# A change to a kernel

A Trainium2 kernel in raw Bass. Each change is traced through the code before it is run; then its result is given, and at the end why.

## The inputs

From the reference program:

~~~python
D_MODEL = 1024
BATCH = 1
SEQ = 1024
DEPTH = 1
CHUNK = 64
Q_BLOCK = 128
EPS = 1e-6
POOL_WIDTH = D_MODEL // 4
POOL_WINDOWS = (2, 4, 8, 16)
POOL_GROUPS = len(POOL_WINDOWS)
POOL_GROUP = POOL_WIDTH // POOL_GROUPS
GLA_WIDTH = D_MODEL // 4
GLA_HEADS = 4
GLA_HEAD_DIM = GLA_WIDTH // GLA_HEADS
GLA_GATE_RANK = 16
GLA_TAU = 16.0
FOX_WIDTH = D_MODEL - POOL_WIDTH - GLA_WIDTH
FOX_HEAD_DIM = 64
FOX_HEADS = FOX_WIDTH // FOX_HEAD_DIM
D_FF = ((-(-8 * D_MODEL // 3)) + 255) // 256 * 256
IN_SIZES = (POOL_WIDTH,
            GLA_WIDTH, GLA_WIDTH, GLA_WIDTH, GLA_WIDTH,
            GLA_GATE_RANK,
            FOX_WIDTH, FOX_WIDTH, FOX_WIDTH,
            FOX_HEADS)
IN_WIDTH = sum(IN_SIZES)
CTX_LEN = 256
GRID_W = 64
N_MIXERS = 3
N_ATTN = (DEPTH + 2) // N_MIXERS
N_FNET = (DEPTH + 1) // N_MIXERS
N_RWKV = DEPTH // N_MIXERS
NORM_EPS = 1e-6
DA_HEADS = 8
DA_HEAD_DIM = D_MODEL // DA_HEADS // 2
ROPE_BASE = 10000.0
SUBLN_EPS = 1e-5
FN_GROUPS = 8
def setup_inputs(seed=0):
    out = dict(first_inputs(seed))
    for name, value in second_inputs(seed + 1).items():
        if name != "x":
            out[name + "_2"] = value
    return out
def setup_inputs(seed=0):
    import zlib
    import numpy as np
    out = dict(_drawn_inputs(seed))
    spreads = {}
    factors = {'ln1': 3.414,
     'b_a': 3.943,
     'gla_gn': 8.0,
     'ln2': 4.226,
     'ln_f': 2.736,
     'ctx_2': 4.021,
     'c_ctx_2': 2.996,
     'norm_gain_2': 8.0,
     'ada_b_2': 3.912,
     'final_gain_2': 7.858,
     'da_lam_q_2': 8.0,
     'da_lam_k_2': 8.0,
     'da_subln_gain_2': 22.206}
    for name, (base, spread) in spreads.items():
        noise = np.random.default_rng([zlib.crc32(name.encode()), seed]).standard_normal(out[name].shape)
        drawn = base * np.exp(spread * noise) if base else spread * noise
        out[name] = jnp.asarray(drawn.astype(out[name].dtype))
    for name, factor in factors.items():
        out[name] = (out[name] * factor).astype(out[name].dtype)
    return out
~~~

## The kernel

This version passes the check below. Parts that the changes do not touch are left out, as marked.

~~~python
import math
from collections import namedtuple
from contextlib import ExitStack
import numpy as np
import concourse.bass as bass
from concourse import mybir
F32 = mybir.dt.float32
F32R = mybir.dt.float32r
U32 = mybir.dt.uint32
ACT = mybir.ActivationFunctionType
ALU = mybir.AluOpType
AX = mybir.AxisListType
P = 128
D = 1024
KT = D // P
SEQ = 1024
NT = SEQ // P
HALF = SEQ // 2
CTX = 256
NKEY = SEQ + CTX
# ... lines 21 to 23 left out
D_FF = 2816
ADA_TILES = 3 * D // P
FT = D_FF // P
CHUNK = 64
NCH = SEQ // CHUNK
EPS = 1e-6
# ... lines 30 to 48 left out
class Core:
    def __init__(self, nc, ctx, dram):
        self.nc, self.ctx, self.d, self.sems = nc, ctx, dram, []
# ... lines 52 to 55 left out
        at = nc.sbuf_base
# ... lines 57 to 65 left out
        self.psum = ctx.enter_context(nc.psum_tensor("psum", [P, 8 * 512], F32))
        self.ps = [self.psum[:, i * 512:(i + 1) * 512] for i in range(8)]
    def sb(self, name, shape, dt):
        return self.ctx.enter_context(self.nc.sbuf_tensor(name, shape, dt))
# ... lines 70 to 76 left out
class Phase:
    def __init__(self, core, name):
        self.core, self.name, self.stack = core, name, ExitStack()
# ... lines 80 to 84 left out
    def sb(self, name, shape, dt):
        return self.stack.enter_context(self.core.nc.sbuf_tensor(f"{self.name}_{name}", shape, dt))
# ... lines 87 to 89 left out
    def __init__(self, ph, core, bufs, last, pieces, raws=2):
# ... lines 91 to 93 left out
        self.core, self.bufs, self.last, self.pieces = core, bufs, last, pieces
        self.loaded = [ph.sem(f"w_loaded{b}") for b in range(2)]
        self.hi = [ph.sem(f"w_hi{b}") for b in range(2)]
        self.lo = [ph.sem(f"w_lo{b}") for b in range(2)]
# ... lines 98 to 117 left out
        before = [x for x in range(c) if self.bufs[x] == b]
# ... lines 119 to 123 left out
    def round_hi(self, act, i, c):
        b = self.bufs[c]
        act.wait_ge(self.loaded[b], self.nth(i, c) * 16 + 16)
        if not self.in_place:
            self.wait_free(act, i, c)
        act.activation(self.core.wh[:, b, :], self.raw[:, self.raw_of[b], :], ACT.Copy).then_inc(self.hi[b], 1)
# ... lines 130 to 148 left out
        last = pe.matmul(out, wl, rh, start=False, stop=(k == KT - 1))
# ... lines 150 to 154 left out
    def done(self, i, p):
        return (i + 1) * self.pieces + p + 1
# ... lines 157 to 162 left out
        self.rows = [slice(z * DH, (z + 1) * DH) for z in range(2)]
# ... lines 164 to 190 left out
    def __init__(self, ph, core, y, hi, lo, groups, width, gain, bias=None, first_bank=0, slots=None, tmp=None):
        self.core, self.y, self.hi_t, self.lo_t = core, y, hi, lo
        self.groups, self.width, self.gain, self.bias = groups, width, gain, bias
        self.bank, self.slots = (lambda n: core.ps[first_bank + n % 4]), slots or groups * width
        self.ready = ph.sem("y_ready")
        self.turned = ph.sem("h_turned")
        self.hi = ph.sem("h_hi")
        self.lo = ph.sem("h_lo")
        self.tmp_done = ph.sem("h_tmp")
        self.tmp = tmp if tmp is not None else ph.sb("h_tmp", [P, 2, width * P], F32) if bias else None
    def pe(self, pe, g, ks=range(KT)):
        if 0 in ks:
            pe.wait_ge(self.ready, g + 1)
        for k in ks:
            n = g * KT + k
            if n >= 4:
                pe.wait_ge(self.lo, n - 3)
            for t in range(self.width):
                last = pe.transpose(self.bank(n)[:, t * P:(t + 1) * P],
                                    self.y[:, (g * self.width + t) % self.slots, k * P:(k + 1) * P], self.core.ident[:, :])
            last.then_inc(self.turned, 1)
    def act(self, act, g):
        w = self.width * P
        for k in range(KT):
            n = g * KT + k
            act.wait_ge(self.turned, n + 1)
            act.activation(self.hi_t[:, k, g * w:(g + 1) * w], self.bank(n)[:, 0:w], ACT.Identity,
                           scale=self.gain(k), bias=self.bias(k) if self.bias else 0.0).then_inc(self.hi, 1)
# ... lines 219 to 238 left out
        self.core = core
        self.loaded = [ph.sem(f"w_loaded{b}") for b in range(2)]
        self.hi = [ph.sem(f"w_hi{b}") for b in range(2)]
        self.lo = [ph.sem(f"w_lo{b}") for b in range(2)]
# ... lines 243 to 245 left out
    def pair(self, i, c, first=False):
        b, use = ((0, i * 2 + 4), (1, i + 5), (0, i * 2 + 5))[c]
# ... lines 248 to 250 left out
    def done(self, i, p):
        return i * self.PAIR_PIECES + self.FRONT_PIECES + p + 1
# ... lines 253 to 255 left out
        b, use, free = tile
# ... lines 257 to 259 left out
    def round_hi(self, act, tile):
        b, use, _ = tile
        act.wait_ge(self.loaded[b], use * 16 + 16)
        act.activation(self.core.wh[:, b, :], self.core.wraw[:, b, :], ACT.Copy).then_inc(self.hi[b], 1)
    def subtract_lo(self, pool, tile):
        b, use, _ = tile
# ... lines 266 to 269 left out
        b, use, _ = tile
# ... lines 271 to 277 left out
        last = pe.matmul(out, wl, rh, start=False, stop=(k == KT - 1))
        if k == KT - 1:
            last.then_inc(self.piece_done, 1)
def mixers(core, mix, mix_at, gates):
    nc, d, ps = core.nc, core.d, core.ps
    PAIRS, UNITS = 4, 16
    SLOTS, PIECE_BANK, O_BANK, FIRST_BANKS = 32, 7, 6, (6, 7)
# ... lines 285 to 296 left out
        v = [ph.sb(n, [P, NT, P], F32R) for n in ("v_hi", "v_lo")]
# ... lines 298 to 314 left out
        kc = pa.sb("kc", [P, 34], F32)
# ... lines 316 to 318 left out
        over = lambda name, shape, at, dt=F32: nc.alloc_sbuf_tensor_at(name, shape, dt, offset=at)
# ... lines 320 to 329 left out
        v1 = over("gla_v_second", [P, SEQ], pt_at)
# ... lines 331 to 353 left out
        ws = MixerWeights(ph, core)
# ... lines 355 to 469 left out
                pool.sem_inc(s["scaled"], 2)
# ... lines 471 to 554 left out
                def stage(n, p, bank=PIECE_BANK):
                    act.wait_ge(ws.piece_done, ws.done(n, p))
                    act.activation(st[:, p // 2, half(p)], ps[bank][:, :], ACT.Copy).then_inc(s["staged"], 1)
# ... lines 558 to 564 left out
                def v_hi(n, j):
                    act.wait_ge(s["v_turned"], 2 * n + j + 1)
                    act.activation(v[0][:, 4 * j:4 * j + 4, :], ps[PIECE_BANK][:, :].rearrange("p (t m) -> p t m", t=4),
                                   ACT.Copy).then_inc(s["v_hi"], 1)
# ... lines 569 to 708 left out
                def inverse(g):
                    c = slice(4 * g, 4 * g + 4)
                    dve.wait_ge(s_ss, 2 * g + 2)
                    dve.tensor_scalar(ss[:, c], ss[:, c], 1.0 / D, EPS, ALU.mult, ALU.add).then_inc(s_ms, 1)
                    dve.wait_ge(s_rt, g + 1)
                    dve.reciprocal(ss[:, c], ss[:, c]).then_inc(s_inv, 1)
# ... lines 715 to 795 left out
                def v_lo(n, j):
                    dve.wait_ge(s["v_hi"], 2 * n + j + 1)
                    dve.tensor_tensor(v[1][:, 4 * j:4 * j + 4, :], ps[PIECE_BANK][:, :].rearrange("p (t m) -> p t m", t=4),
                                      v[0][:, 4 * j:4 * j + 4, :].bitcast(F32), ALU.subtract).then_inc(s["v_done"], 1)
# ... lines 800 to 1017 left out
                def turn_v(n, j):
                    if j == 0:
                        pe.wait_ge(s["staged"], 6 * n + 6)
                    else:
                        pe.wait_ge(s["v_done"], 2 * n + 1)
                    for t in range(4):
                        at = (4 * j + t) * P
                        last = pe.transpose(ps[PIECE_BANK][:, t * P:(t + 1) * P], st[:, 2, at:at + P], core.ident[:, :])
                    last.then_inc(s["v_turned"], 1)
# ... lines 1027 to 1136 left out
class RowProjection:
    def __init__(self, ph, core, feat, w_src, raw, wh, wl):
        self.core, self.feat, self.w_src, self.raw, self.wh, self.wl = core, feat, w_src, raw, wh, wl
        self.loaded = [ph.sem(f"row_loaded{b}") for b in range(2)]
        self.fhi, self.flo, self.whi, self.wlo = (ph.sem(n) for n in ("feat_hi", "feat_lo", "row_hi", "row_lo"))
        self.mm, self.read = ph.sem("tile_mm"), ph.sem("tile_read")
# ... lines 1143 to 1147 left out
    def act(self, act, feat_ready):
        for k in range(KT):
            feat_ready(act, k)
            act.activation(self.core.hh[:, k, :], self.feat[:, k, :], ACT.Copy).then_inc(self.fhi, 1)
            act.wait_ge(self.loaded[k % 2], 16 * (k // 2) + 16)
            act.activation(self.wh[:, k, :], self.raw[:, k % 2, :], ACT.Copy).then_inc(self.whi, 1)
# ... lines 1154 to 1158 left out
    def dve(self, dve):
        for k in range(KT):
            dve.wait_ge(self.fhi, k + 1)
            dve.tensor_tensor(self.core.hl[:, k, :], self.feat[:, k, :], self.core.hh[:, k, :].bitcast(F32),
                              ALU.subtract).then_inc(self.flo, 1)
# ... lines 1164 to 1182 left out
    def banks(self, t):
# ... lines 1184 to 1187 left out
        self.core, self.rows, self.hi_t, self.lo_t, self.tmp, self.gain, self.bias = core, rows, hi, lo, tmp, gain, bias
        self.ready, self.turned, self.hi, self.lo, self.whole_act, self.whole_dve = (
            ph.sem(n) for n in ("t_ready", "t_turned", "t_hi", "t_lo", "t_whole_act", "t_whole_dve"))
    def bank(self, n):
        return self.core.ps[n % 4][:, :]
    def pe(self, pe, g, k):
        n = g * KT + k
        if k == 0:
            pe.wait_ge(self.ready, g + 1)
        if n >= 4:
            pe.wait_ge(self.lo, n - 3)
        for t in range(4):
            last = pe.transpose(self.bank(n)[:, t * P:(t + 1) * P], self.rows[:, t, k * P:(k + 1) * P], self.core.ident[:, :])
        last.then_inc(self.turned, 1)
    def act(self, act, g, k):
        n = g * KT + k
        act.wait_ge(self.turned, n + 1)
        act.activation(self.hi_t[:, k, g * HALF:(g + 1) * HALF], self.bank(n), ACT.Identity,
                       scale=self.gain(k), bias=self.bias(k)).then_inc(self.hi, 1)
        if k in self.ON_ACT:
            if n >= 2:
                act.wait_ge(self.lo, n - 1)
            act.activation(self.tmp[:, n % 2, :], self.bank(n), ACT.Identity, scale=self.gain(k), bias=self.bias(k))\
               .then_inc(self.whole_act, 1)
# ... lines 1212 to 1226 left out
SecondHalf = namedtuple("SecondHalf", "sync pool act dve pe turn add scaled squares means roots inverse normalised whole "
                        "s_t s_add s_ss s_x3 s_st3 s_hc s_gate_st mm wlo ahi alo raw_at hc x3_row")
def second_half(core, ph, pg, pd, mix, mix_at, hid, hid_at):
# ... lines 1230 to 1236 stand in the diff
    ssc = pg.sb("ctx_ss", [P, 2], F32)
    ss2 = pd.sb("ss", [P, 2, NT], F32)
# ... lines 1239 to 1243 left out
    ctx = over("ctx_rows", [P, 2, D], hid_at + 20 * row)
# ... lines 1245 to 1252 left out
    a_hi = over("down_a_hi", [P, 2, HALF], mix_at + 6 * row, F32R)
    a_lo = over("down_a_lo", [P, 2, HALF], mix_at + 7 * row, F32R)
    lnf = over("down_ln_f", [P, D], core.hl_at + 7 * row)
# ... lines 1256 to 1263 stand in the diff
    s_st = [ph.sem(f"x1_stored{g}") for g in range(2)]
    s_ss, s_ms, s_rt, s_inv = (ph.sem(n) for n in ("squares", "means", "roots", "inverse"))
    tr = Transposes(ph, core, yn, core.hh, core.hl, NT, 1, lambda k: core.cols[:, C_LN2 + k:C_LN2 + k + 1],
                    first_bank=4, slots=2)
    ws = Weights(pg, core, [0, 1], [1, 3], 4, raws=0)
# ... lines 1269 to 1271 left out
    s_cx, s_css, s_cms, s_crt, s_crec, s_cy, s_ct, s_chi, s_ctmp, s_clo, s_hc_st, s_hc = (
        pg.sem(f"ctx_{n}") for n in ("loaded", "squares", "means", "roots", "inverse", "rows", "turned", "hi", "whole", "lo",
# ... lines 1274 to 1277 left out
    whi, wlo, ahi, alo, mm = (pd.sem(n) for n in ("w_hi", "w_lo", "act_hi", "act_lo", "mm"))
# ... lines 1279 to 1281 left out
    s_t, s_sum = pd.sem("scaled"), pd.sem("summed")
    s_x3, s_st3 = pd.sem("x3_ready"), pd.sem("x3_stored")
    rows = lambda t: y0[:, t, :] if t < 4 else hid[:, t - 4, :]
# ... lines 1285 to 1288 left out
    tiles = lambda g: range(4 * g, 4 * g + 4)
    nothing = lambda _: None
    def rounds(eng, g, body, stages=()):
        first = len(stages) if g else 1
        for i in range(first):
            body(i, i == 0, False)
            if g:
                stages[i](eng)
        with eng.Fori(first, FT // 2 - 1) as i:
            body(i, False, False)
        body(FT // 2 - 1, False, True)
    def sync_program(sync):
# ... lines 1301 to 1320 left out
        def tile(i):
            load_weights(i + 2)
            load_ada(i + 1 + EXTRA)
# ... lines 1324 to 1341 left out
        for g in range(2):
            def body(i, first, last):
# ... lines 1344 to 1351 left out
            def store_gate(_):
# ... lines 1353 to 1355 left out
            def load_x1(_):
                sync.wait_ge(ahi, FT + 4)
                sync.wait_ge(alo, FT + 4)
                for t in tiles(1):
                    sync.dma_start(rows(t), d["x1"][t, :, :]).then_inc(s_x1[t], 16)
            def store_x3(_):
# ... lines 1362 to 1368 stand in the diff
        load_x(0)
# ... lines 1370 to 1383 left out
        for g in range(2):
            def body(i, first, last):
                for b in range(2):
# ... lines 1387 to 1406 stand in the diff
        act.activation(sq[:, :], rows(t), ACT.Square, accum_out=ss2[:, j, t:t + 1]).then_inc(s_ss2, 1)
    def roots(act, g):
        act.wait_ge(s_ms2, g + 1)
        act.activation(ss2[:, :, 4 * g:4 * g + 4], ss2[:, :, 4 * g:4 * g + 4], ACT.Sqrt, scale=1.0 / D).then_inc(s_rt2, 1)
    def act_program(act):
# ... lines 1412 to 1421 left out
        def silu(i, p, done):
            act.wait_ge(ws.piece_done, done)
            act.activation(hid[:, i, p * HALF:(p + 1) * HALF], ps[p][:, :], ACT.Silu).then_inc(s_silu, 1)
# ... lines 1425 to 1428 left out
        def tile(i):
            for c in range(2):
# ... lines 1431 to 1472 stand in the diff
        dve.wait_ge(s_x1[t], 16)
        dve.tensor_tensor(rows(t), core.psum[:, (t % 4) * 1024:(t % 4 + 1) * 1024], rows(t), ALU.add).then_inc(s_add, 1)
    def scaled(dve, t):
        if t % 4 == 0:
            dve.wait_ge(s_row, 16)
        dve.wait_ge(s_ss2, t + 1 if t < 4 else SECOND_SQUARES[t])
        dve.tensor_tensor(rows(t), rows(t), lnf[:, :], ALU.mult).then_inc(s_t, 1)
    SECOND_SQUARES = {4: 9, 5: 10, 6: 12, 7: 14}
    def means(dve, g):
        c = slice(4 * g, 4 * g + 4)
        dve.wait_ge(s_ss2, 8 * g + 8)
        dve.tensor_scalar(ss2[:, 0, c], ss2[:, 0, c], EPS * D, None, ALU.add).then_inc(s_mean, 1)
        dve.wait_ge(s_mean, g + 1)
        dve.scalar_tensor_tensor(ss2[:, 1, c], ss2[:, 0, c], EPS, ss2[:, 1, c], ALU.mult, ALU.add).then_inc(s_ms2, 1)
    def inverse(dve, g):
        c = slice(4 * g, 4 * g + 4)
        dve.wait_ge(s_rt2, g + 1)
        dve.reciprocal(ss2[:, :, c], ss2[:, :, c]).then_inc(s_rec, 1)
    def normalised(dve, g):
        if g:
            dve.wait_ge(turn.turned, KT)
        else:
            dve.wait_ge(s_x3, 4)
        dve.wait_ge(s_rec, g + 1)
        for t in tiles(g):
            last = dve.tensor_scalar(y0[:, t % 4, :], rows(t), ss2[:, 1, t:t + 1], None, ALU.mult)
        last.then_inc(turn.ready, 1)
    def ctx_bank(k):
        return ps[4 + k // 2][:, (k % 2) * CTX:(k % 2 + 1) * CTX]
    def dve_program(dve):
# ... lines 1503 to 1526 left out
        def gated(i, p, done):
            dve.wait_ge(s_silu, 2 * i + p + 3)
# ... lines 1529 to 1538 stand in the diff
        for i in range(EXTRA + 1):
            modulate(i)
        def tile(i):
            for p in range(2):
# ... lines 1543 to 1549 stand in the diff
            last = dve.tensor_tensor(core.mods[:, 0:16, j], core.mods[:, 0:16, j], core.cols[:, C_ADA:C_ADA + 16], ALU.add)
        step(last)
        for j in range(2):
# ... lines 1553 to 1566 stand in the diff
            dve.wait_ge(s_chi, 2 * (k // 2) + 2)
            if k >= 2:
                dve.wait_ge(s_clo, k - 1)
            dve.tensor_scalar(ctx_tmp[:, k % 2, :], ctx_bank(k), core.mods[:, 8 + k, 1:2], core.mods[:, k, 1:2],
                              ALU.mult, ALU.add).then_inc(s_ctmp, 1)
            dve.wait_ge(s_ctmp, k + 1)
            dve.tensor_tensor(hc_made[1][:, k, :], ctx_tmp[:, k % 2, :], hc_made[0][:, k, :].bitcast(F32),
                              ALU.subtract).then_inc(s_clo, 1)
# ... lines 1575 to 1583 left out
        dve.tensor_tensor(core.mods[:, 16:24, 0], core.mods[:, 16:24, 0], core.cols[:, C_ADA + 16:C_ADA + 24], ALU.add)\
           .then_inc(s_gate, 1)
        for g in range(2):
# ... lines 1587 to 1602 stand in the diff
        first, second = range(0, 4), range(4, KT)
# ... lines 1604 to 1630 left out
        def tile(i):
            for p in range(4):
                if p % 2 == 0:
                    ws.wait_tile(pe, i + 1, p // 2)
                pe.wait_ge(s_silu if p < 2 else s_prod, (i + 1) * 2 + p % 2 + 1)
                piece(i + 1, p)
        with pe.Fori(0, CTX_AT + 1) as i:
            tile(i)
        pe.wait_ge(s_cy, 1)
# ... lines 1640 to 1644 left out
        with pe.Fori(CTX_AT + 1, FT - 1) as i:
            tile(i)
# ... lines 1647 to 1655 stand in the diff
        for g in range(2):
            def body(i, first, last):
                if g and last:
                    for t in range(4):
# ... lines 1660 to 1663 left out
                        for b in range(2):
                            if t == 0:
                                pe.wait_ge(wlo, 2 * FT + b + 1)
                                pe.wait_ge(alo, 2 * FT + b - 1)
                            done = products(g, t, b, False, True)
                        done.then_inc(s_sum, 1)
                    return
                for b in range(2):
# ... lines 1672 to 1674 left out
                    for t in (0, 2, 3, 1) if first and b == 0 and g == 0 else range(4):
# ... lines 1676 to 1679 left out
                        done = products(g, t, b, first and b == 0, last)
# ... lines 1681 to 1690 left out
        self.rows = [slice(z * DH, (z + 1) * DH) for z in range(2)]
# ... lines 1692 to 1711 left out
class HeadWeights:
    BUF = {"q": 0, "k": 1, "z": 0, "v": 1}
    SOURCE = {"q": 0, "k": 1, "v": 2, "z": 3}
    PIECES, FIRST = 10, 3
    def __init__(self, ph, core):
        self.core = core
        self.loaded = [ph.sem(f"w_loaded{b}") for b in range(2)]
        self.hi = [ph.sem(f"w_hi{b}") for b in range(2)]
        self.lo = [ph.sem(f"w_lo{b}") for b in range(2)]
# ... lines 1721 to 1723 left out
    def done(self, h, p):
        return h * self.PIECES + self.FIRST + p + 1
# ... lines 1726 to 1732 left out
    def round_hi(self, act, h, c):
        b = self.BUF[c]
        act.wait_ge(self.loaded[b], self.nth(h, c) * 16 + 16)
        act.activation(self.core.wh[:, b, :], self.core.wraw[:, b, :], ACT.Copy).then_inc(self.hi[b], 1)
# ... lines 1737 to 1750 left out
        last = pe.matmul(out, wl, rh, start=False, stop=(k == KT - 1))
        if k == KT - 1:
            last.then_inc(self.piece_done, 1)
def differential_attention(core, ph, mix_at, lead):
    nc, d, ps, hc = core.nc, core.d, core.ps, lead.hc
    STEPS = 2 * NKT
    TILE = "qqkkkzz"
    FROM = (0, 1, 1, 0, 2, 0, 1)
    BANK = (1, 2, 1, 2, 1, 6, 7)
    V_FROM, V_BANK = (2, 0, 1), (6, 7, 6)
    CONTEXT = 2
    TURN_BANK, O_BANK, SS_BANK, VT_BANK = (7, 6, 5), (0, 3), (4, 7), (4, 2, 6)
# ... lines 1763 to 1779 left out
    if True:
        pr = place("probs", [P, 8, NKEY], 0)
        pt = [place(n, [P, 2, HALF], at, F32R) for n, at in (("pt_hi", 40), ("pt_lo", 44))]
        vT = place("v_features", [P, NKEY], 64)
# ... lines 1784 to 1798 left out
        first_hi, first_lo = (nc.alloc_sbuf_tensor_at(f"diff_first_k_{n}", [P, D], F32R, offset=lead.raw_at + 4 * D * j)
                              for j, n in enumerate(("hi", "lo")))
        first_raw = nc.alloc_sbuf_tensor_at("diff_first_k_whole", [P, D], F32, offset=lead.raw_at + 4 * D)
# ... lines 1802 to 1811 stand in the diff
                return ps[bank][:, :]
            return ps[bank][:, 0:CTX]
        names = ("rope cos_term shuffled sin_term rotated qk_hi qk_done v_copied z_copied z_done v_turned v_hi v_done "
                 "score0 score1 max0 max1 prob0 prob1 rsum nl comb scaled pt_turned pt_hi pt_lo pv_done o_copied ss_done ln "
                 "rstd o_step o_ready o_stored")
        s = {n: ph.sem(n) for n in names.split()}
# ... lines 1818 to 1829 left out
        with nc.Block() as block:
            @block.sync
            def _(sync):
# ... lines 1833 to 1899 left out
            def _(pool):
# ... lines 1901 to 1921 left out
                pool.sem_inc(s["scaled"], 2)
# ... lines 1923 to 1925 left out
                pool.tensor_tensor(first_lo[:, :], first_raw[:, :], first_hi[:, :].bitcast(F32), ALU.subtract)\
                    .then_inc(s_first_lo, 1)
# ... lines 1928 to 1934 stand in the diff
# ... lines 1935 to 1937 left out
            def _(act):
# ... lines 1939 to 1943 left out
                def qk_hi(h, j, z):
                    if j < 4:
                        act.wait_ge(s["rotated"], 4 * h + j + 1)
                    else:
                        act.wait_ge(ws.piece_done, ws.done(h, 4))
# ... lines 1949 to 1955 left out
                def v_copy(h, j, again=True):
                    n, at = CTX if V_FROM[j] == CONTEXT else HALF, V_FROM[j] * HALF
                    act.wait_ge(ws.piece_done, ws.v_done(h, j))
# ... lines 1959 to 1968 stand in the diff
                    v_hi(h, j)
                def output(h, g):
                    act.wait_ge(s["pv_done"], STEPS * h + NKT * (g + 1) + TURNS)
                    act.wait_ge(s["o_step"], 2 * h + g + 1)
                    act.activation(ob[:, :], ps[O_BANK[g]][:, :], ACT.Copy).then_inc(s["o_copied"], 1)
# ... lines 1974 to 2066 left out
                def first_split(name):
                    c, part, _ = FIRST[name]
# ... lines 2069 to 2081 left out
                ws.round_hi(act, 0, "q")
                sums(4, 0, 1)
# ... lines 2084 to 2091 stand in the diff
                act.sem_inc(ws.loaded[1], 16)
# ... lines 2093 to 2120 stand in the diff
                square(HEADS2 - 1, 1)
                rstd(HEADS2 - 1, 1)
            @block.vector
            def _(dve):
# ... lines 2125 to 2130 left out
                def terms(h, j):
# ... lines 2132 to 2136 left out
                    dve.stream_shuffle(rsn[:, :], ps[BANK[j]][:, :], swap).then_inc(s["shuffled"], 1)
                def rotated(h, j):
                    dve.wait_ge(s["cos_term"], 4 * h + j + 1)
                    dve.wait_ge(s["sin_term"], 4 * h + j + 1)
                    dve.tensor_tensor(rc[:, :], rc[:, :], rsn[:, :], ALU.add).then_inc(s["rotated"], 1)
                def qk_lo(h, j, z):
# ... lines 2143 to 2146 left out
                        last = qk.rest_k(dve, rc, z, FROM[j] * HALF, HALF)
# ... lines 2148 to 2157 stand in the diff
                    dve.tensor_reduce(nm[:, qb % 2, z:z + 1], core.psum[:, 1536 * z:1536 * z + NKEY], AX.X, ALU.max,
                                      negate=True).then_inc(s[f"max{z}"], 1)
                def ratios(h, qb):
# ... lines 2161 to 2164 left out
                    dve.wait_ge(s["scaled"], u + 1)
                    dve.reciprocal(rr[:, b, :], rs[:, b, :]).then_inc(s["rsum"], 1)
# ... lines 2167 to 2222 left out
                def first_terms(name):
                    n = ROTATED.index(name)
                    dve.wait_ge(s["rope"], FIRST_ROPE[name])
                    dve.wait_ge(ws.piece_done, first_done[name])
                    if n:
                        dve.wait_ge(s["qk_done"], 2 * SPLIT.index(ROTATED[n - 1]) + 2)
                    dve.tensor_tensor(rc[:, :], first_bank(name), rope[:, 0, :], ALU.mult).then_inc(s["cos_term"], 1)
                    dve.stream_shuffle(rsn[:, :], first_bank(name), swap).then_inc(s["shuffled"], 1)
                def first_rest(name):
                    c, part, _ = FIRST[name]
                    for z in range(2):
# ... lines 2234 to 2240 left out
                        last.then_inc(s["qk_done"], 1)
                rows = lead.turn
                lead.add(dve, 4)
                lead.add(dve, 5)
                lead.scaled(dve, 4)
# ... lines 2246 to 2259 stand in the diff
                first_terms("q0")
                lead.means(dve, 1)
# ... lines 2262 to 2282 stand in the diff
            def _(pe):
# ... lines 2284 to 2286 left out
                def contract(h, p, k):
                    c, ctx = TILE[p], FROM[p] == CONTEXT
                    if k == 0:
# ... lines 2290 to 2293 left out
                        elif p < 5:
                            pe.wait_ge(s["shuffled"], 4 * h + p - 1)
                        elif p == 5:
                            pe.wait_ge(s["v_done"], 3 * h + 3)
                        else:
                            pe.wait_ge(s["ln"], 2 * h + 1)
                    hi, lo = (hc[0], hc[1]) if ctx else (core.hh, core.hl)
                    n, at = (CTX, 0) if ctx else (HALF, FROM[p] * HALF)
                    ws.contract(pe, c, ps[BANK[p]][:, 0:n], hi, lo, at, n, k)
                def contract_v(h, j, k):
                    ctx = V_FROM[j] == CONTEXT
                    if k == 0:
                        if j == 0:
                            ws.wait_tile(pe, h, "v")
                        if j == 2:
                            pe.wait_ge(s["v_copied"], 3 * h + 1)
                        else:
                            pe.wait_ge(s["z_copied"], 2 * h + j - 1)
# ... lines 2312 to 2329 stand in the diff
                        n = min(HALF, NKEY - a)
                        out = core.psum[:, 1536 * z + a:1536 * z + a + n]
                        last = qk.multiply(pe, out, z, slice(qb * P, (qb + 1) * P), slice(a, a + n))
                    last.then_inc(s[f"score{z}"], 1)
                def turn(h, n, more):
                    g, kt = n // NKT, n % NKT
                    if kt == 0:
                        pe.wait_ge(s["scaled"], h * 8 + 4 * g + 6)
                    if n == 0 and more:
                        pe.wait_ge(s["v_copied"], 3 * h + 6)
# ... lines 2340 to 2358 left out
                def squares(h, g):
                    pe.wait_ge(s["o_copied"], 2 * (2 * h + g) + 3)
                    pe.matmul(ps[SS_BANK[g]][:, :], ones[:, :], rt[:, :], start=True, stop=True)\
# ... lines 2362 to 2368 stand in the diff
                            if p < 7:
# ... lines 2370 to 2398 left out
                def first(name, ks=range(KT), split=False):
                    c, part, _ = FIRST[name]
# ... lines 2401 to 2417 left out
                for k in range(4):
                    rows.pe(pe, 0, 4 + k)
                    first("q0", (k,), split=True)
                first("q0", range(4, KT), split=True)
                ws.wait_tile(pe, 0, "v")
# ... lines 2423 to 2448 stand in the diff
    nc, d, ps = core.nc, core.d, core.ps
    with Phase(core, "out") as ph:
# ... lines 2451 to 2463 left out
        with nc.Block() as block:
            @block.sync
            def _(sync):
# ... lines 2467 to 2476 left out
            def _(pool):
# ... lines 2478 to 2483 left out
            def _(act):
# ... lines 2485 to 2491 left out
            def _(dve):
# ... lines 2493 to 2508 left out
            def _(pe):
# ... lines 2510 to 2514 left out
        core = Core(nc, ctx, d)
# ... lines 2516 to 2523 left out
            hid = first.enter_context(nc.sbuf_tensor("hid", [P, FT, SEQ], F32))
# ... lines 2525 to 2611 left out
~~~

## The check

Each version is built for the chip and then run in the instruction-level simulator with its race detector on. The run must end, and the outputs must be finite and agree with the reference within bounds. A version can fail by a data race, a semaphore race, a deadlock, NaN or inf, wrong values, a read of memory that it has not written, or a refusal by the build. The simulator fills memory that was never written with NaN and refuses most reads of bytes that still belong to an earlier tile. The race detector takes semaphore waits and drains, with what follows from them, as order. Queue order serves between TensorE's matmuls and transposes, except in the row-tile case below; on another engine it does not order a compute instruction's write after an earlier compute instruction's read, whatever the distance. It also counts as data races, when nothing orders them, two engines on one PSUM bank and 32-partition quadrant, reads included; two matmuls from different row tiles of one tiling mode into one bank and quadrant; and two Pool instructions in which different Q7 cores both read or both write the same 16 partitions, the cores being counted from each operand's start partition. A wait on an engine's compute instruction covers its earlier compute instructions. Most reads of SBUF or PSUM bytes last written under another tensor's name are refused, padding included.

## Change 1, to the kernel above

~~~diff
--- before.py
+++ after.py
@@ -1230,7 +1230,7 @@
     nc, d, ps = core.nc, core.d, core.ps
     row = 4 * SEQ
     EXTRA = ADA_TILES - FT
-    CTX_AT, STAGES = 14, 8
+    SUMS_AT, CTX_AT, STAGES = 5, 14, 9
     over = lambda name, shape, at, dt=F32: nc.alloc_sbuf_tensor_at(name, shape, dt, offset=at)
     sq = ph.sb("sq", [P, D], F32)
     ss = ph.sb("ss", [P, NT], F32)
@@ -1256,8 +1256,8 @@
     tmp = over("down_h_tmp", [P, 2, HALF], mix_at + 113 * 1024)
     last_wh, last_wl = (over(f"down_last_w_{n}", [P, 2, D], mix_at + (69 + 8 * j) * 1024, F32R)
                         for j, n in enumerate(("hi", "lo")))
+    last_a = [over(f"down_last_a_{n}", [P, 2, HALF], mix_at + (88 + 4 * j) * 1024, F32R) for j, n in enumerate(("hi", "lo"))]
     hc = [over(n, [P, KT, CTX], hid_at + (4 + 2 * j) * row, F32R) for j, n in enumerate(("hc_hi", "hc_lo"))]
-    ah, al = [a_hi[:, b, :] for b in range(2)], [a_lo[:, b, :] for b in range(2)]
     y = mix
     op = RowProjection(ph, core, mix, d["w_o"], w_raw, w_hi, w_lo)
     s_x = [ph.sem(f"x_loaded{b}") for b in range(2)]
@@ -1362,7 +1362,7 @@
                 for t in tiles(0):
                     sync.wait_ge(s_x3, t + 1)
                     sync.dma_start(d["x3"][t, :, :], x3_row(t)).then_inc(s_st3, 16)
-            rounds(sync, g, body, [nothing, store_gate, nothing, load_x1, nothing, nothing, nothing, store_x3])
+            rounds(sync, g, body, [nothing, store_gate, nothing, load_x1, nothing, nothing, nothing, nothing, store_x3])
     def pool_program(pool):
         def load_x(t):
             pool.dma_start(x[:, t % 2, :], d["x"][t, :, :]).then_inc(s_x[t % 2], 16)
@@ -1387,20 +1387,23 @@
                     hi, lo = weights(g, last, b)
                     pool.wait_ge(whi, g * FT + 2 * i + b + 1)
                     pool.tensor_tensor(lo, raw[:, b, :], hi.bitcast(F32), ALU.subtract).then_inc(wlo, 1)
-            def x3_first(_):
+            def x3_first(pool):
                 pool.wait_ge(ahi, FT + 8)
                 pool.wait_ge(alo, FT + 8)
-                whole(pool, 0)
-            rounds(pool, g, body, 5 * [nothing] + [x3_first])
+                whole(pool, 0, (0, 1))
+            rounds(pool, g, body, 5 * [nothing] + [x3_first, lambda pool: whole(pool, 0, (2, 3))])
         for g in range(2):
             pool.wait_ge(s_st[g], 64)
     def weights(g, last, b):
         return (last_wh[:, b, :], last_wl[:, b, :]) if g and last else (core.wh[:, b, :], core.wl[:, b, :])
-    def whole(pool, g):
+    def features(g, last, b):
+        a = last_a if g and last else (a_hi, a_lo)
+        return a[0][:, b, :], a[1][:, b, :]
+    def whole(pool, g, ts):
         pool.wait_ge(s_rec, g + 1)
         if g:
             pool.wait_ge(turn.ready, 2)
-        for t in tiles(g):
+        for t in ts:
             pool.tensor_scalar(x3_row(t), rows(t), ss2[:, 0, t:t + 1], 1.0, ALU.mult, ALU.mult).then_inc(s_x3, 1)
     def squares(act, t, j):
         act.wait_ge(s_t if j else s_add, t + 1)
@@ -1431,42 +1434,50 @@
                 ws.round_hi(act, i + 1, c)
             for p in range(2):
                 silu(i + 1, p, ws.done(i + 1, p))
-        with act.Fori(0, CTX_AT) as i:
+        with act.Fori(0, SUMS_AT) as i:
             tile(i)
         act.wait_ge(s_cx, 16)
         for t in range(2):
             act.activation(sq[:, :], ctx[:, t, :], ACT.Square, accum_out=ssc[:, t:t + 1]).then_inc(s_css, 1)
             act.wait_ge(s_css, t + 1)
+        tile(SUMS_AT)
         act.wait_ge(s_cms, 1)
         act.activation(ssc[:, :], ssc[:, :], ACT.Sqrt).then_inc(s_crt, 1)
-        tile(CTX_AT)
+        with act.Fori(SUMS_AT + 1, CTX_AT + 1) as i:
+            tile(i)
+        for c in range(2):
+            ws.round_hi(act, CTX_AT + 2, c)
         act.wait_ge(s_mods, 1)
         for k in range(KT):
             act.wait_ge(s_ct, k // 2 + 1)
             act.activation(hc_made[0][:, k, :], ctx_bank(k), ACT.Identity, scale=core.mods[:, 8 + k, 1:2],
                            bias=core.mods[:, k, 1:2]).then_inc(s_chi, 1)
-        with act.Fori(CTX_AT + 1, FT - 1) as i:
+        for p in range(2):
+            silu(CTX_AT + 2, p, ws.done(CTX_AT + 2, p))
+        with act.Fori(CTX_AT + 2, FT - 1) as i:
             tile(i)
         act.wait_ge(s_hc_st, 64)
         for g in range(2):
             def body(i, first, last):
                 for b in range(2):
                     n = g * FT + 2 * i + b
+                    hi = features(g, last, b)[0]
                     if g == 0 and first:
-                        act.activation(ah[b], hid[:, 2 * i + b, 0:HALF], ACT.Copy).then_inc(ahi, 1)
+                        act.activation(hi, hid[:, 2 * i + b, 0:HALF], ACT.Copy).then_inc(ahi, 1)
                         act.wait_ge(ws.piece_done, ws.done(FT - 1, 2 * b + 1))
                     act.wait_ge(loaded[b], (g * (FT // 2) + i) * 16 + 16)
-                    act.wait_ge(mm, n + 1)
+                    if not (g and last):
+                        act.wait_ge(mm, n + 1)
                     act.activation(weights(g, last, b)[0], raw[:, b, :], ACT.Copy).then_inc(whi, 1)
                     if not (g == 0 and first):
-                        act.activation(ah[b], hid[:, 2 * i + b, g * HALF:(g + 1) * HALF], ACT.Copy).then_inc(ahi, 1)
+                        act.activation(hi, hid[:, 2 * i + b, g * HALF:(g + 1) * HALF], ACT.Copy).then_inc(ahi, 1)
             def squares_of(j):
                 def stage(act):
                     for t in tiles(0):
                         squares(act, t, j)
                         act.wait_ge(s_ss2, 4 * j + t + 1)
                 return stage
-            rounds(act, g, body, [squares_of(0), squares_of(1), nothing, lambda act: roots(act, 0)])
+            rounds(act, g, body, [squares_of(0), nothing, squares_of(1), nothing, lambda act: roots(act, 0)])
     def add(dve, t):
         if t >= 4:
             dve.wait_ge(s_sum, t - 3)
@@ -1529,10 +1540,10 @@
             dve.wait_ge(ws.piece_done, done)
             o = slice(p * HALF, (p + 1) * HALF)
             dve.tensor_tensor(hid[:, i, o], ps[2 + p][:, :], hid[:, i, o], ALU.mult).then_inc(s_prod, 1)
-        def rest(g, n, b):
+        def rest(g, n, b, last=False):
+            hi, lo = features(g, last, b)
             dve.wait_ge(ahi, g * FT + n + 1)
-            dve.tensor_tensor(al[b], hid[:, n, g * HALF:(g + 1) * HALF], ah[b].bitcast(F32),
-                              ALU.subtract).then_inc(alo, 1)
+            dve.tensor_tensor(lo, hid[:, n, g * HALF:(g + 1) * HALF], hi.bitcast(F32), ALU.subtract).then_inc(alo, 1)
         for p in range(2):
             gated(0, p, first_done(p + 2))
         dve.wait_ge(s_cond_silu, 1)
@@ -1543,7 +1554,18 @@
                 if p == 1:
                     modulate(i + 1 + EXTRA)
                 gated(i + 1, p, ws.done(i + 1, p + 2))
-        with dve.Fori(0, CTX_AT) as i:
+        with dve.Fori(0, SUMS_AT) as i:
+            tile(i)
+        dve.wait_ge(s_css, 2)
+        dve.tensor_scalar(ssc[:, :], ssc[:, :], 1.0 / D, EPS, ALU.mult, ALU.add).then_inc(s_cms, 1)
+        tile(SUMS_AT)
+        dve.wait_ge(s_crt, 1)
+        dve.reciprocal(ssc[:, :], ssc[:, :]).then_inc(s_crec, 1)
+        dve.wait_ge(s_crec, 1)
+        for t in range(2):
+            last = dve.tensor_scalar(ctx[:, t, :], ctx[:, t, :], ssc[:, t:t + 1], None, ALU.mult)
+        last.then_inc(s_cy, 1)
+        with dve.Fori(SUMS_AT + 1, CTX_AT) as i:
             tile(i)
         dve.wait_ge(s_ada_done, 2 * 2 * KT + 2)
         for j in range(2):
@@ -1553,14 +1575,6 @@
             last = dve.scalar_tensor_tensor(core.mods[:, 8:16, j], core.mods[:, 8:16, j], 1.0,
                                             core.cols[:, C_NG:C_NG + KT], ALU.add, ALU.mult)
         last.then_inc(s_mods, 1)
-        dve.wait_ge(s_css, 2)
-        dve.tensor_scalar(ssc[:, :], ssc[:, :], 1.0 / D, EPS, ALU.mult, ALU.add).then_inc(s_cms, 1)
-        dve.wait_ge(s_crt, 1)
-        dve.reciprocal(ssc[:, :], ssc[:, :]).then_inc(s_crec, 1)
-        dve.wait_ge(s_crec, 1)
-        for t in range(2):
-            last = dve.tensor_scalar(ctx[:, t, :], ctx[:, t, :], ssc[:, t:t + 1], None, ALU.mult)
-        last.then_inc(s_cy, 1)
         tile(CTX_AT)
         dve.wait_ge(s_mods, 1)
         for k in range(KT):
@@ -1587,16 +1601,18 @@
             def body(i, first, last):
                 for b in range(2):
                     if not (g == 0 and first):
-                        rest(g, 2 * i + b, b)
+                        rest(g, 2 * i + b, b, last)
                     if g and first and b == 0:
                         dve.wait_ge(mm, FT + 2)
                         for t in tiles(0):
                             add(dve, t)
-            def scaled_first(dve):
-                for t in tiles(0):
-                    scaled(dve, t)
-            rounds(dve, g, body, [nothing, scaled_first, nothing, lambda dve: means(dve, 0), nothing,
-                                  lambda dve: inverse(dve, 0), nothing, lambda dve: normalised(dve, 0)])
+            def scaled_first(*ts):
+                def stage(dve):
+                    for t in ts:
+                        scaled(dve, t)
+                return stage
+            rounds(dve, g, body, [nothing, scaled_first(0, 1), scaled_first(2, 3), nothing, lambda dve: means(dve, 0),
+                                  lambda dve: inverse(dve, 0), nothing, nothing, lambda dve: normalised(dve, 0)])
     def pe_program(pe):
         ws.start_pieces(pe)
         op.pe_first(pe)
@@ -1647,9 +1663,9 @@
         pe.sem_inc(mm, 2)
         pe.wait_ge(s_clo, KT)
         def products(g, t, b, start, stop):
-            for f, w, m in ((ah, 0, 0), (ah, 1, 1), (al, 0, 2)):
+            for f, w, m in ((0, 0, 0), (0, 1, 1), (1, 0, 2)):
                 for c in range(2):
-                    last = pe.matmul(core.ps[2 * t + c][:, :], f[b][:, t * P:(t + 1) * P],
+                    last = pe.matmul(core.ps[2 * t + c][:, :], features(g, stop, b)[f][:, t * P:(t + 1) * P],
                                      weights(g, stop, b)[w][:, c * 512:(c + 1) * 512],
                                      start=(start and m == 0), stop=(stop and b == 1 and m == 2))
             return last
@@ -1802,10 +1818,11 @@
         ws = HeadWeights(ph, core)
         s_first_loaded, s_first_hi, s_first_lo = (ph.sem(f"first_k_{n}") for n in ("loaded", "hi", "lo"))
         FIRST = {"q0": ("q", 0, 4), "v0": ("v", 0, 5), "k0": ("k", 0, 6), "vc": ("v", CONTEXT, 7), "kc": ("k", CONTEXT, 4),
-                 "q1": ("q", 1, 5), "v1": ("v", 1, 0), "k1": ("k", 1, 1)}
+                 "k1": ("k", 1, 5), "v1": ("v", 1, 7), "q1": ("q", 1, 0)}
         first_done = {name: n + 1 for n, name in enumerate(FIRST)}
-        ROTATED, SPLIT, COPIED = ("q0", "k0", "q1", "k1"), ("q0", "k0", "kc", "q1", "k1"), ("v0", "vc", "v1")
-        FIRST_ROPE = {"q0": 16, "k0": 16, "q1": 32, "k1": 32}
+        ROTATED, SPLIT = ("q0", "k0", "k1", "q1"), ("q0", "k0", "kc", "k1", "q1")
+        FIRST_VT_BANK = (6, 2, 6)
+        FIRST_ROPE = {"q0": 16, "k0": 16, "k1": 32, "q1": 32}
         def first_bank(name):
             c, part, bank = FIRST[name]
             if part != CONTEXT:
@@ -1928,7 +1945,7 @@
                 pool.wait_ge(ws.lo[1], 1)
                 pool.sem_inc(ws.lo[1], 1)
                 sine_term(0, 0)
-                lead.whole(pool, 1)
+                lead.whole(pool, 1, range(4, NT))
                 for j in range(1, 4):
                     sine_term(0, j)
                 ws.subtract_lo(pool, 0, "z")
@@ -1959,10 +1976,10 @@
                     if j == 0 and again:
                         act.wait_ge(s["v_turned"], 3 * h)
                     act.activation(vT[:, at:at + n], ps[V_BANK[j]][:, 0:n], ACT.Copy).then_inc(s["v_copied"], 1)
-                def v_hi(h, j):
+                def v_hi(h, j, banks=VT_BANK):
                     at, n = VT[j]
                     act.wait_ge(s["v_turned"], 3 * h + j + 1)
-                    act.activation(v[0][:, at:at + n, :], ps[VT_BANK[j]][:, 0:n * P].rearrange("p (t m) -> p t m", t=n),
+                    act.activation(v[0][:, at:at + n, :], ps[banks[j]][:, 0:n * P].rearrange("p (t m) -> p t m", t=n),
                                    ACT.Copy).then_inc(s["v_hi"], 1)
                 def next_v_hi(h, j):
                     act.wait_ge(s["pv_done"], STEPS * (h - 1) + NKT + VT[j][0] + VT[j][1] + TURNS)
@@ -2084,8 +2101,8 @@
                 ws.round_hi(act, 0, "v")
                 sums(5, 0, 2)
                 sums(4, 1, 3)
-                rows.act(act, 0, 0)
-                rows.act(act, 0, 1)
+                for k in range(3):
+                    rows.act(act, 0, k)
                 act.wait_ge(s_first_loaded, 16)
                 act.activation(first_hi[:, :], first_raw[:, :], ACT.Copy).then_inc(s_first_hi, 1)
                 act.wait_ge(ws.loaded[1], 16)
@@ -2093,28 +2110,31 @@
                 act.wait_ge(ws.hi[1], 1)
                 act.sem_inc(ws.hi[1], 1)
                 sums(6, 0, 4)
+                rows.act(act, 0, 3)
                 sums(5, 1, 5)
-                rows.act(act, 0, 2)
-                rows.act(act, 0, 3)
+                rows.act(act, 0, 4)
                 sums(7, 0, 6)
+                rows.act(act, 0, 5)
                 sums(6, 1, 7)
-                for k in range(4, 7):
-                    rows.act(act, 0, k)
+                rows.act(act, 0, 6)
                 sums(7, 1, 8)
                 rows.act(act, 0, 7)
                 lead.roots(act, 1)
                 first_v("v0")
-                for k in range(KT):
+                for k in range(4):
+                    rows.act(act, 1, k)
+                first_split("q0")
+                for k in range(4, KT):
                     rows.act(act, 1, k)
                 first_v("vc")
-                for name in ("q0", "k0", "kc"):
+                for name in ("k0", "kc"):
                     first_split(name)
                 first_v("v1")
+                first_split("k1")
+                for j in range(3):
+                    v_hi(0, j, FIRST_VT_BANK)
                 first_split("q1")
                 ws.round_hi(act, 0, "z")
-                first_split("k1")
-                for j in range(3):
-                    v_hi(0, j)
                 next_v(1)
                 heads(act, scores, values, next_v)
                 output(HEADS2 - 1, 1)
@@ -2148,10 +2168,10 @@
                     else:
                         last = qk.rest_k(dve, ps[BANK[4]], z, SEQ, CTX)
                     last.then_inc(s["qk_done"], 1)
-                def v_lo(h, j):
+                def v_lo(h, j, banks=VT_BANK):
                     at, n = VT[j]
                     dve.wait_ge(s["v_hi"], 3 * h + j + 1)
-                    dve.tensor_tensor(v[1][:, at:at + n, :], ps[VT_BANK[j]][:, 0:n * P].rearrange("p (t m) -> p t m", t=n),
+                    dve.tensor_tensor(v[1][:, at:at + n, :], ps[banks[j]][:, 0:n * P].rearrange("p (t m) -> p t m", t=n),
                                       v[0][:, at:at + n, :].bitcast(F32), ALU.subtract).then_inc(s["v_done"], 1)
                 def maxes(h, qb, z):
                     dve.wait_ge(s[f"score{z}"], h * 8 + qb + 1)
@@ -2246,14 +2266,14 @@
                 rows.dve(dve, 0, 0)
                 rows.dve(dve, 0, 1)
                 lead.add(dve, 6)
+                rows.dve(dve, 0, 2)
                 lead.scaled(dve, 5)
-                rows.dve(dve, 0, 2)
                 rows.dve(dve, 0, 3)
                 lead.add(dve, 7)
+                rows.dve(dve, 0, 4)
                 lead.scaled(dve, 6)
-                rows.dve(dve, 0, 4)
+                rows.dve(dve, 0, 5)
                 lead.scaled(dve, 7)
-                rows.dve(dve, 0, 5)
                 rows.dve(dve, 0, 6)
                 dve.wait_ge(lead.s_t, NT)
                 rows.dve(dve, 0, 7)
@@ -2262,21 +2282,24 @@
                 lead.inverse(dve, 1)
                 lead.normalised(dve, 1)
                 rotated(0, 0)
-                for k in range(KT):
+                for k in range(5):
                     rows.dve(dve, 1, k)
                 first_rest("q0")
+                for k in range(5, KT):
+                    rows.dve(dve, 1, k)
                 first_terms("k0")
                 rotated(0, 1)
                 first_rest("k0")
                 first_rest("kc")
+                first_terms("k1")
+                rotated(0, 2)
+                first_rest("k1")
+                v_lo(0, 0, FIRST_VT_BANK)
+                v_lo(0, 1, FIRST_VT_BANK)
                 first_terms("q1")
-                rotated(0, 2)
+                v_lo(0, 2, FIRST_VT_BANK)
+                rotated(0, 3)
                 first_rest("q1")
-                first_terms("k1")
-                rotated(0, 3)
-                first_rest("k1")
-                for j in range(3):
-                    v_lo(0, j)
                 heads(dve, scores, values)
                 gated(HEADS2 - 1, 1)
             @block.tensor
@@ -2312,18 +2335,20 @@
                     hi, lo = (hc[0], hc[1]) if ctx else (core.hh, core.hl)
                     n, at = (CTX, 0) if ctx else (HALF, V_FROM[j] * HALF)
                     ws.contract(pe, "v", ps[V_BANK[j]][:, 0:n], hi, lo, at, n, k)
-                def turn_v(h, j):
+                def turn_v(h, j, banks=VT_BANK):
                     at, n = VT[j]
                     pe.wait_ge(s["v_copied"], 3 * h + 3)
                     for t in range(n):
-                        last = pe.transpose(ps[VT_BANK[j]][:, t * P:(t + 1) * P], vT[:, (at + t) * P:(at + t + 1) * P],
+                        last = pe.transpose(ps[banks[j]][:, t * P:(t + 1) * P], vT[:, (at + t) * P:(at + t + 1) * P],
                                             core.ident[:, :])
                     last.then_inc(s["v_turned"], 1)
-                def score(h, qb, z):
+                def score(h, qb, z, early):
                     pe.wait_ge(s[f"prob{z}"], h * 8 + qb + 1)
                     if qb == 0 and z == 0:
-                        pe.wait_ge(s["qk_done"], 10 * h + 10)
+                        pe.wait_ge(s["qk_done"], 10 * h + (8 if early else 10))
                         pe.wait_ge(s["v_done"], 3 * h + 2)
+                    if early and qb == 4 and z == 0:
+                        pe.wait_ge(s["qk_done"], 10)
                     if qb == 0 and z == 1:
                         pe.wait_ge(s["o_copied"], 4 * h + 1)
                     for a in range(0, NKEY, HALF):
@@ -2362,7 +2387,7 @@
                       .then_inc(s["ss_done"], 1)
                 def scores(h, tail, more):
                     for slot in range(16):
-                        score(h, slot // 2, slot % 2)
+                        score(h, slot // 2, slot % 2, not tail)
                         if slot == 0 and tail:
                             squares(h - 1, 1)
                         for p, k in (z_and_v if more else z_alone)[slot]:
@@ -2423,26 +2448,30 @@
                 first("v0")
                 pe.wait_ge(lead.s_add, 8)
                 pe.wait_ge(s_first_lo, 1)
-                first("k0")
+                first("k0", range(0, 2))
                 for k in range(4):
                     rows.pe(pe, 1, k)
+                first("k0", range(2, KT))
                 pe.wait_ge(lead.s_hc, 32)
-                first("vc")
-                for k in range(4):
-                    rows.pe(pe, 1, 4 + k)
-                    if k == 0:
-                        pe.wait_ge(s["shuffled"], 1)
-                        first("kc")
-                    if k == 1:
-                        pe.wait_ge(s["v_copied"], 1)
-                    first("q1", (k - 1,) if k else (), split=True)
-                first("q1", range(3, KT), split=True)
+                rows.pe(pe, 1, 4)
+                first("vc", range(0, 4))
+                rows.pe(pe, 1, 5)
+                first("vc", range(4, KT))
+                rows.pe(pe, 1, 6)
+                pe.wait_ge(s["shuffled"], 1)
+                first("kc")
+                rows.pe(pe, 1, 7)
+                pe.wait_ge(s["v_copied"], 1)
+                first("k1", split=True)
+                pe.wait_ge(s["v_copied"], 2)
                 first("v1")
-                first("k1")
+                first("q1", range(0, 4))
                 pe.wait_ge(s["shuffled"], 2)
-                pe.wait_ge(s["qk_done"], 2 * SPLIT.index("kc") + 2)
-                for j in range(3):
-                    turn_v(0, j)
+                turn_v(0, 0, FIRST_VT_BANK)
+                turn_v(0, 1, FIRST_VT_BANK)
+                first("q1", range(4, KT))
+                pe.wait_ge(s["v_done"], 1)
+                turn_v(0, 2, FIRST_VT_BANK)
                 heads(pe, scores, values)
                 squares(HEADS2 - 1, 1)
 def block_output(core, feat):
~~~

### Trace

1. Hunks in order.
   - Constants: `SUMS_AT` = 5, `STAGES` = 9.
   - `last_a`: two [P,2,HALF] tiles at `mix_at` + 88 and 92 KiB. `ah`/`al` become `features(g, last, b)`.
   - Sync and pool stage lists have nine entries; `whole` takes a list of tiles.
   - ACT: context squares after 5 tiles, root after tile 5, hi weights of tile 16 rounded before the context rounding, no `mm` wait in the last round, square stages moved.
   - DVE: `rest` uses `features`; context means, inverse and rows move to tile 5; `scaled_first` is split.
   - PE: `products` uses `features`.
   - Attention: order is q0, v0, k0, vc, kc, k1, v1, q1. Banks are k1 5, v1 7, q1 0. `FIRST_VT_BANK` = (6, 2, 6).
   - ACT, DVE and PE sequences are reordered; `score` gains `early`; `scores` passes `not tail`.

2. Context move. ACT increments `s_css` twice after trips 0 to 4, then runs `tile(5)`. DVE waits `s_css` 2, increments `s_cms`, runs `tile(5)`, and waits `s_crt` 1. ACT reaches the root after its own `tile(5)`, which needs only pieces and loads. DVE's `gated` for that tile needs silu values issued before the root. No cycle. `s_cy` is raised far before PE waits for it, after its `Fori(0, 15)`.

3. Tile 16 weights. ACT has finished trips 0 to 14, that is silu of tiles 1 to 15, when it runs `ws.round_hi(act, 16, c)`. PE's `Fori(0, 15)` covers pieces of tiles 1 to 15 before the `s_cy` wait, so the buffer release does not depend on the context rounding. The two silus follow, and the loop resumes at i = 16, which handles tile 17. The count is unbroken.

4. Down projection. In the last round of g = 1, `weights` and `features` both select separate tiles, so `mm` is not needed to protect `a_hi` or `wh`. ACT writes `last_a[0]` before `ahi`, DVE writes `last_a[1]` after its `ahi` wait, and PE waits `alo` ≥ 2*FT + b - 1 with `wlo` ≥ 2*FT + b + 1. With `first` rounds pre-counted by hidden increments, the offset is unchanged from the context line. `last_a` spans 88 to 96 KiB, clear of `last_wh`/`last_wl` at 69 to 85 KiB and of `tmp` at 113. Other users of that span are in lines left out.

5. Stage lists. `rounds` has nine trips for g = 1, then `Fori(9, 10)` and trip 10. DVE scales tiles 0 and 1 at stage 1 and 2 and 3 at stage 2. ACT's second squares at stage 2 wait `s_t` 1 to 4. Means at stage 4 wait `s_ss2` 8, roots are at ACT stage 4, inverse at DVE stage 5, pool uses `s_rec` at 5 and 6, and normalised waits `s_x3` 4 at stage 8. Each wait has its producer at an equal or earlier stage, with no return dependency on the consumer.

6. First pieces: semaphore order. PE issues the pieces in the order of `FIRST`, so `first_done` is right. `SPLIT` = q0, k0, kc, k1, q1 matches both ACT's and DVE's order. DVE runs five rows of half 1 before `first_rest("q0")`; ACT runs four, then `first_split("q0")`, which needs `rotated` 1, raised before DVE's rows. ACT then does row 4, which DVE awaits. No cycle.

7. Banks. kc in bank 4 follows q0 and waits `shuffled` 1. k1 in bank 5 follows v0 and waits `v_copied` 1. v1 in bank 7 follows vc and waits `v_copied` 2. `turn_v(0, 0)` in bank 6 follows k0 and waits `shuffled` 2. `turn_v(0, 2)` reuses bank 6 after `v_done` 1, the last reader of turn 0. Bank 2 held row transposes; their guard is the k1 piece's per-k waits, whose lines are left out.

8. Who reads bank 0 last? PE writes q1 there: `first("q1", range(0, 4))`, then turns 0 and 1, then `first("q1", range(4, KT))`, bringing `piece_done` to 8. DVE then runs `first_terms("q1")`, which waits for that 8 and reads `first_bank("q1")`, i.e. `ps[0]`, twice: the `tensor_tensor` into `rc` (`cos_term`) and the `stream_shuffle` into `rsn` (`shuffled` 4).

9. Who writes bank 0 next? After `turn_v(0, 2)` PE enters `heads`, where `score(0, 0, 0, early)` targets `core.psum[:, 1536 * z + a ...]`. With z = 0 and a = 0 that is columns 0 to 511, all of bank 0. For head 0 there is no preceding head, so `tail` is false and `early` is true, consistent with the `qk_done` 10 wait at qb = 4.

10. Which waits precede that write? `prob0` ≥ 1, `qk_done` ≥ 8 in place of 10, and `v_done` ≥ 2. DVE's order is `first_rest("k1")` (`qk_done` 8), `v_lo(0, 0)`, `v_lo(0, 1)` (`v_done` 2), `first_terms("q1")`. Both values can be reached before the bank 0 reads start. `turn_v(0, 2)` adds only `v_done` 1 and `v_copied` 3, also earlier.

11. Could `prob0` ≥ 1 close it? It is the value before any probability is made, so it comes from an initial credit in lines left out. DVE's printed sequence from `first_terms("q1")` to `heads` contains no such increment, and ACT's from `first_split("q1")` has none either. The old `qk_done` 10 covered q1's splitting and hence both reads. No printed wait on `shuffled` 4 or `cos_term` 4 remains on PE before `score`.

12. Timing. DVE needs `piece_done` 8 before reading, while PE needs only a short batch of transposes before starting scores. The scores overwrite bank 0 while the cos product or the shuffle reads it. The PSUM page of the Trainium skill says a TensorE write and a VectorE access on one bank and quadrant at once are a collision, so this is a hazard even beyond the overwritten values.

13. Rest of the change: `score` at qb = 4 waits for q1's split, which is correct for query rows 512 onward, and z = 1 uses banks 3 to 5, where k1 was read before `qk_done` 8. The remaining fault is the unguarded bank 0. It is met at the first score of head 0; wrong values would only follow from it. The forecast is a data race between PE's score matmul and DVE's reads of q1.

Verdict before the run: it fails with a data race (chance of passing: 10 in 100).

### Result

The version failed with a data race.

~~~text
PsumBankConflict: PSUM bank conflict (core 0): DVE READ(psum) and the earlier PE WRITE(psum) both use PSUM bank 0, partitions 0-31, and nothing orders them: the earlier instruction is PE instruction #6104 and engine DVE is only synchronized with PE instructions through #6100.
Prior Instruction I-9355 :  PE Matmult out=[dt.float32@psum_set:[[4096, 128], [1, 512]]] in=[dt.float32r@diff_k_hi_lo_3816_set:[[2560, 128], [1, 512]], dt.float32r@diff_q_lo_twice_3815_set:[[2048, 128], [1, 128]]] start_tensor_calc=False stop_tensor_calc=True tile_size=(128, 128) tile_position=(0, 0) 
Current Instruction I-6676 : DVE TensorTensor wait:S[diff_qk_done]>=8 out=[dt.float32@diff_rope_cos_3820_set:[[512, 128], [1, 512]]] in=[dt.float32@psum_set:[[4096, 128], [1, 512]], dt.float32@diff_rope_half_3819_set:[[1024, 128], [1, 512]]] op=AluOpType.mult  update:S[diff_cos_term]++1
~~~

## Trying a fix

Steps 8 to 11 found this: PE #6104, a score matmul, writes PSUM bank 0 while DVE I-6676, the `cos_term` product of `first_terms("q1")` with its `qk_done` 8 wait, reads it. DVE's synchronization ends at PE #6100. PE needs `shuffled` 4, which also covers the earlier `cos_term` read.

~~~diff
--- before.py
+++ after.py
@@ -2473,4 +2473,5 @@
                 pe.wait_ge(s["v_done"], 1)
                 turn_v(0, 2, FIRST_VT_BANK)
+                pe.wait_ge(s["shuffled"], 4)
                 heads(pe, scores, values)
                 squares(HEADS2 - 1, 1)
~~~

The names q0, k0, k1 and q1 give four `shuffled` increments, the fourth after both DVE reads of bank 0. DVE needs `piece_done` 8 and `qk_done` 8 for them, and neither comes from a score, so no cycle arises. The early start before q1's split stays. Banks 1 to 5 look guarded. The risk is a second fault in left-out lines, such as the probability tiles or the z weights, hidden so far. Chance of passing: 80 in 100.

The patched version passed the check.

The run confirms that no race is left under the check; the patched version was not run on a chip. The patch cures the fault: the first score starts with bank 0, so the wait sits where the order is owed. The early start before q1's split stays. Given up is only a chance to write the score's other banks first. "Banks 1 to 5 look guarded" partly guessed at left-out waits.

## Why change 1 failed

PSUM is guarded by bank and quadrant: a TensorE write must be ordered, by waits or by what follows from them, after earlier accesses to the same bank and quadrant by another engine. The check states this, and the Trainium skill's PSUM page gives the same rule. In the passing kernel q1 and k1 sat in banks 5 and 1, and `qk_done` 10 covered all their DVE reads before the first score. The change moved q1 to bank 0 and lowered that wait to 8, a count that DVE reaches before it reads q1.

A chip could be harmed (not run): the skill page reports a collision error and wrong reads, and scores could replace q1.

The trace in hindsight. The forecast was right. Steps 8 to 10 decided it. Two side statements of the trace are false, without effect on the forecast. Step 1 gives the pool stage list nine entries, but `5 * [nothing]` plus two makes seven; the sync list has nine. Step 5's nine trips before the `Fori` hold, among the printed calls, for sync and DVE only: `rounds` takes the length of each engine's list, so pool has seven and ACT five.

Step 11 guessed at an "initial credit" for `prob0`. The result settles that nothing hidden in it orders this pair. Step 9 took `tail` as false for head 0 although the caller is left out. Step 7 left bank 2's guard to unseen lines, step 4 relied on "hidden increments" and left other users of the `last_a` span open; the race report does not settle those, though the patched version keeps those parts and passed.

To carry over. When a change relaxes a semaphore threshold so that work starts before the last operand is ready, list every PSUM bank and every other buffer whose earlier accesses the old threshold also covered, and check each against what the early work reads and writes.
